# Two-layer transformer trunk: windowed attention, gated feed-forward, adaptive layer norms

A Trainium2 kernel in Tile, and a series of changes to it. Each change is traced through the code, then its result is given.

The kernel keeps 1152 tokens as nine 128-token tiles and holds their transposed activations in `H` as a high and a low float32r part, so a full matrix product with `H` takes three TensorE passes into PSUM. In each layer `attention` works through heads and `ffn` ends in `down`, which accumulates numbered products in PSUM banks and finishes each token tile with `tail`. For layer 0 a row is normalised, and its tail then transposes it, applies the next layer's affine and writes that tile's columns of `H`. The generator `kv` begins layer 1's value projection inside `down` and is run to its end in `attention`. Semaphores are generated from the traced reads and writes of each buffer, while pools with `bufs=1` such as `w0p` and `x2p` hand one slot from tile to tile.

## The inputs

The reference program's inputs, by name, type and shape:

~~~text
x_prompt: float32 [1, 1024, 1024]
x_sample: float32 [8, 16, 1024]
c_prompt: float32 [1, 1024]
c_sample: float32 [8, 1024]
cache_a_k: float32 [1, 8, 128, 4, 64]
cache_a_v: float32 [1, 8, 128, 4, 64]
cache_b_k: float32 [8, 256, 16, 64]
cache_b_v: float32 [8, 256, 16, 64]
state_conv: float32 [2, 8, 2, 5632]
w_ada: float32 [2, 1024, 6144]
b_ada: float32 [2, 6144]
ln_g: float32 [2, 2, 1024]
ln_b: float32 [2, 2, 1024]
w_qkv_a: float32 [1, 1024, 1536]
w_o_a: float32 [1, 1024, 1024]
sinks_a: float32 [1, 16]
t5_table: float32 [32, 16]
w_ada_kv: float32 [1024, 2048]
b_ada_kv: float32 [2048]
w_kv_b: float32 [1024, 2048]
w_q_b: float32 [1, 1024, 1024]
w_o_b: float32 [1, 1024, 1024]
relpos_b: float32 [1, 16, 257]
w_up: float32 [2, 1024, 5632]
conv_w: float32 [2, 3, 5632]
conv_b: float32 [2, 5632]
w_down: float32 [2, 2816, 1024]
~~~

## The kernel

This version passes the check below. Parts that the changes do not touch are left out, as marked.

~~~python
import math
from contextlib import ExitStack
import numpy as np
import concourse.bass as bass
import concourse.tile as tile
from concourse import mybir
from concourse.masks import make_identity
F32 = mybir.dt.float32
F32R = mybir.dt.float32r
AF = mybir.ActivationFunctionType
ALU = mybir.AluOpType
D = 1024
NT = 9
TOK = 1152
FF = 2816
NFF = 22
BLK = ((0, 384), (384, 384), (768, 384))
ALPHA = 4.0 ** 0.25
SCALE = 0.125
EPS = 1e-5
NP = (10, 6)
SB = ([0, 1, 2, 3], [0, 1, 2, 3])
TB = ([5, 6], [5, 6])
OB = ([7], [7])
LAG = (3, 2)
VT = (0, 3, 6, 7)
NB = ((0, 5, 0, 320), (5, 9, 320, 576))
LV = ((0, 1, 2, 8, 3, 4, 5, 6, 7), (0, 1, 2, 6, 7, 8, 3, 4, 5))
NK = NFF // 2
NPL = 2
KEEP = (4, 6)
TAILS = ({1: 8}, {0: 0, 2: 1, 5: 2, 8: 3}, {})
BGA = 0.6
BGF = 1.3
QAT = {}
# ... lines 36 to 40 left out
OAT = {51: (0, 1, 2), 52: (3,), 53: (4,), 54: (5,), 55: (6,)}
CAT = {52: 0, 53: 1, 54: 2, 55: 3, 56: 4, 57: 5, 58: 6}
WAT = {52: 0, 54: 1, 56: 3, 59: 2}
ITEMS = [24 + 3 * k for k in range(8)] + [51 + (3 * k) // 2 for k in range(8)]
EL = "p"
VA = ()
BIG = 1e30
# ... lines 48 to 52 left out
    def next(self):
        if self.first:
            return self.first.pop(0)
        r = self.items[self.i % len(self.items)]
        self.i += 1
        return r
class Arena:
    def __init__(self, t, base=0):
        self.t = t
        self.o = base
# ... lines 63 to 66 left out
    def ring(self, k, n):
        return Ring([self.take(n) for _ in range(k)])
# ... lines 69 to 71 left out
    def __init__(self, c, a, h):
        self.c, self.a, self.h = c, a, h
        self.p = []
class Pair:
    def __init__(self, head, g, half):
        self.head = head
        self.g = g
# ... lines 79 to 81 left out
class Trunk:
    def __init__(self, ctx, tc, I, O):
# ... lines 84 to 88 left out
        mem = ctx.enter_context(tc.tile_pool(name="mem", bufs=1))
        psp = ctx.enter_context(tc.tile_pool(name="psp", bufs=1, space=bass.MemoryType.PSUM))
        dr = ctx.enter_context(tc.tile_pool(name="dr", bufs=1, space=bass.MemoryType.DRAM))
        self.x2p = ctx.enter_context(tc.tile_pool(name="x2p", bufs=1))
        self.w0p = ctx.enter_context(tc.tile_pool(name="w0p", bufs=1))
        self.x1p = ctx.enter_context(tc.tile_pool(name="x1p", bufs=1))
        self.H = mem.tile([128, 2, 8, TOK], F32R, name="H")
        NW = 3
        wh = mem.tile([128, NW, 1024], F32R, name="wh")
        wl = mem.tile([128, NW, 1024], F32R, name="wl")
        ws = mem.tile([128, 2, 1024], F32, name="ws")
# ... lines 100 to 104 left out
        self.X2 = self.x2p.tile([128, 4608], F32R, name="x2r", tag="x2")
        self.NF = 12672
        self.F = mem.tile([128, self.NF], F32, name="F")
        C = mem.tile([128, 1830], F32, name="C")
# ... lines 109 to 119 left out
        self.PS = psp.tile([128, 8, 512], F32, name="PS")
        R = (256, 1024)
        self.kH = [dr.tile([2, R[l], 1024], F32, name=f"kH{l}") for l in range(2)]
        self.kS = [dr.tile([R[l], 128], F32, name=f"kS{l}") for l in range(2)]
        self.vH = [dr.tile([1024, R[l] // 64, 128], F32, name=f"vH{l}") for l in range(2)]
        self.vS = [dr.tile([128, R[l]], F32, name=f"vS{l}") for l in range(2)]
        self.oN = dr.tile([7, 128, 1024], F32, name="oN")
        self.oSD = dr.tile([4, 128, 128], F32, name="oSD")
        self.rD = [dr.tile([16, 1024], F32, name=f"rD{l}") for l in range(2)]
        self.xd = [dr.tile([TOK, D], F32, name=f"xd{i}") for i in range(3)]
        self.hmD = dr.tile([NT, 128, 1024], F32, name="hmD")
        self.hD = dr.tile([NT, 128, 1024], F32, name="hD")
        self.actD = dr.tile([NFF, 128, TOK], F32, name="actD")
        self.actS = dr.tile([NK, 2, 128, 1024], F32, name="actS")
        self.wT = [dr.tile([NK, 2, 128, 1024], F32, name=f"wT{l}") for l in range(2)]
        self.gd = dr.tile([4, 9, D], F32, name="gd")
        self.ea = dr.tile([16, 384], F32, name="ea")
        self.eb = dr.tile([16, 768], F32, name="eb")
        self.ska = dr.tile([16, 128 * 384], F32, name="ska")
        self.skb = dr.tile([16, 128 * 768], F32, name="skb")
# ... lines 140 to 142 left out
    def take_w0(self, dt):
        t = self.w0p.tile([128, 2048], dt, name="w0r" if dt == F32R else "w0f", tag="w0")
        self.w0 = (t[:, 0:1024], t[:, 1024:2048])
        if dt == F32R:
            self.wslots[0] = self.w0
    def bank(self, i):
        return self.PS[:, i]
# ... lines 150 to 157 left out
    def eng(self, e):
        return self.nc.vector if e == "v" else self.nc.gpsimd
    def split(self, src, hi, lo, eh, el):
        self.copy(eh, hi, src)
        self.eng(el).tensor_sub(lo, src, hi.bitcast(F32))
    def wload(self, src, eh="a", el="p", dst=None):
        s = self.ws.next()
        self.nc.sync.dma_start(s, src)
        h, l = dst or self.wring.next()
        self.split(s, h, l, eh, el)
        self.step(self.bgrate)
        return h, l
# ... lines 170 to 234 left out
    def affine(self, gi, v0, ln=None, e="p"):
        E = self.eng(e)
        t = self.gbr.next()
        G, B = t[:, 0:72], t[:, 72:144]
        sh = self.adaT[:, v0[0] * 72 : v0[0] * 72 + 72]
        sc = self.adaT[:, v0[1] * 72 : v0[1] * 72 + 72]
        E.tensor_scalar_add(G, sc, 1.0)
        if ln is None:
            E.tensor_copy(B, sh)
        else:
            g = self.lnT[:, ln * 16 : ln * 16 + 8].unsqueeze(2).to_broadcast([128, 8, 9])
            b = self.lnT[:, ln * 16 + 8 : ln * 16 + 16].unsqueeze(2).to_broadcast([128, 8, 9])
            G3 = G.rearrange("p (c r) -> p c r", r=9)
            B3 = B.rearrange("p (c r) -> p c r", r=9)
            E.tensor_mul(B3, G3, b)
            E.tensor_add(B, B, sh)
            E.tensor_mul(G3, G3, g)
        return G.rearrange("p (c r) -> p c r", r=9), B.rearrange("p (c r) -> p c r", r=9)
# ... lines 253 to 262 left out
    def mmT(self, w, out, s0, n):
        H = self.H
# ... lines 265 to 272 left out
    def mmX(self, out, t0, ws, kn, n):
        H = self.H
        i = 0
        for j, w in enumerate(ws):
            for p, a in ((1, 0), (0, 1), (0, 0)):
                for k in range(kn):
# ... lines 279 to 285 left out
                    i += 1
    def kproj(self, l, c, w, banks, tmp):
        for bi, (s0, n) in enumerate(BLK):
            ps = self.bank(banks.next())
            self.mmT(w, ps, s0, n)
            self.kstore(l, c, bi, ps, tmp)
    def kstore(self, l, c, bi, ps, tmp):
# ... lines 293 to 309 left out
        if n > m:
            nc.sync.dma_start(self.kS[l][rows, :], t[:, m:n])
    def vproj(self, l, qs, banks, tmp, cut=NT):
        ws = [[self.wload(self.I[("wv0", "wv1")[l]][q, i]) for i in range(2)] for q in qs]
        for part in (LV[l][:cut], LV[l][cut:]):
            for q, w in zip(qs, ws):
                for t in part:
                    self.vtile(l, q, t, w, banks, tmp)
    def vtile(self, l, q, t, w, banks, tmp):
        nc = self.nc
        o0 = (896, 512)[l]
        cs = slice(q * 256, q * 256 + 256)
        ps = self.bank(banks.next())
        self.mmX(ps, t * 128, w, 4, 256)
        hl, v = tmp.next()
        v = v[:, 0:256]
        ts = slice(t * 128, t * 128 + 128)
        if t < 8:
            h4 = hl[:, 0:512].rearrange("p (h i d) -> p h i d", i=2, d=64)
            p3 = ps[:, 0:256].rearrange("p (h d) -> p h d", d=64)
            nc.scalar.copy(h4[:, :, 0, :], p3)
            nc.vector.tensor_sub(h4[:, :, 1, :], p3, h4[:, :, 0, :].bitcast(F32))
            nc.sync.dma_start(
                self.vH[l][ts, 4 * q : 4 * q + 4, :], hl[:, 0:512].bitcast(F32).rearrange("p (h d) -> p h d", d=128)
            )
        if t * 128 >= o0:
            nc.scalar.copy(v, ps[:, 0:256])
            nc.sync.dma_start(self.O[("va", "vb")[l]][t * 128 - o0 : t * 128 - o0 + 128, cs], v)
        if t == 8:
            nc.sync.dma_start(self.vS[l][:, cs], v)
    def attention(self, l, wk):
        nc, I = self.nc, self.I
        back = (1, 4)[l]
        W = (back + 1) * 128
        P0 = (128, 256)[l]
        KS = P0 + 16
        if l == 0:
            self.X1 = self.x1p.tile([128, 9216], F32R, name="xa", tag="x1")
        xa = Arena(self.X1)
        khi = [xa.take(1024) for _ in range(2)]
        klo = [xa.take(1024), self.wslots[3][1]]
        vst = [xa.take(1024).rearrange("p (k d) -> p k d", d=128) for _ in range(2)]
        qst = [[xa.take(1024) for _ in range(2)] for _ in range(2)]
        def qs(c, a, r, t0, n):
            if c == 7:
                return self.H[r, a, 7, t0 : t0 + n]
            return qst[c % 2][a][r, t0 : t0 + n]
        x2 = Arena(self.X2)
        pts = [(x2.take(512), x2.take(512)) for _ in range(3)]
        pts += [(w[:, 0:512], w[:, 512:1024]) for w in (*self.wslots[2], self.wslots[3][0])]
        pts = Ring(pts)
        rb = self.X2[:, 3840:4352].bitcast(F32)
        fa = Arena(self.F)
        sKt = fa.take(2176)
# ... lines 364 to 369 left out
        pring = Ring([pall[:, i * W : (i + 1) * W] for i in range(NP[l])])
        bias = fa.ring(2, W)
        sa, sc = (fa, fa) if l == 0 else (Arena(self.adaT[:, 0:720]), Arena(self.cT))
        pTs = sa.take(384)
        osm = sc.take(128)
        rl = sc.take(128)
        L = fa.take(128)
        M = sa.take(128) if l == 0 else None
# ... lines 378 to 384 left out
        E = self.ska if l == 0 else self.skb
        EW = 384 if l == 0 else 768
        HS = 128 * EW
        kH, kS, vH, vS = self.kH[l], self.kS[l], self.vH[l], self.vS[l]
        def head_of(c, a):
            return 8 * (c // 4) + 4 * a + c % 4 if l == 0 else 2 * c + a
        kvb = Ring(list(SB[l]))
        ka = Arena(self.F, 10368 if l == 0 else 0)
        kvt = Ring([(self.X2[:, i * 768 : i * 768 + 768], ka.take(384)) for i in (0, 3, 1, 4, 2, 5)])
        if l == 0:
            for bi, (s0, n) in enumerate(BLK):
                for c in range(2):
                    ps = self.bank(2 * bi + c)
                    self.mmT_part(wk[c], ps, s0, n, 1)
                    self.kstore(0, c, bi, ps, kvt)
        if l == 0:
            self.vproj(0, (0,), kvb, kvt)
            self.skew(0)
        else:
            for _ in self.kvrun:
                pass
        nc.gpsimd.memset(qbd[0:64, :, :, 1, :], 0.0)
        nc.gpsimd.memset(qbd[64:128, :, :, 0, :], 0.0)
        self.wring = Ring(self.wslots[0:2])
        sbt = []
        base = E[0:1, :]
        for p in range(2):
            t = sb.next()[:, 0:KS]
            o0 = base.offset + 8 * p * HS + (127 if l == 0 else 383)
            if l:
# ... lines 415 to 422 left out
        def kload(c, a):
            row = c * 128 + 64 * a
            kh, kl = kH[0, row : row + 64, :], kH[1, row : row + 64, :]
            for t, k in ((khi[a], kh), (klo[a], kl)):
                for b in range(2):
# ... lines 428 to 431 left out
        def qblock(c, bi, w):
# ... lines 433 to 436 left out
            if n > m:
                for a in range(2):
                    r = slice(64 * a, 64 * a + 64)
                    nc.scalar.activation(
                        qbd[r, c, :, a, :],
                        ps[r, m:n].rearrange("p (s q) -> p s q", q=16),
                        AF.Copy,
                        scale=-SCALE,
                    )
            for a in range(2):
                r = slice(64 * a, 64 * a + 64)
                o = slice(64 - 64 * a, 128 - 64 * a)
                hi = qs(c, a, r, s0, m)
                nc.scalar.activation(hi, ps[r, 0:m], AF.Copy, scale=-SCALE)
                nc.vector.scalar_tensor_tensor(
                    qs(c, a, o, s0, m), ps[r, 0:m], -SCALE, hi.bitcast(F32), op0=ALU.mult, op1=ALU.subtract
                )
        qw = {}
        def qload(c):
            qw[c] = self.wload(I[("wq0", "wq1")[l]][c])
# ... lines 457 to 501 left out
        def weigh(x):
            who = {}
            for i, (_, k0) in enumerate(x.p):
                for kt in range(k0, 4 * x.h + i + 1):
                    who.setdefault(kt, []).append(i)
            left = sorted(who, key=lambda k: -len(who[k]))
            x.groups = []
            while left:
                t = self.bank(tbk.next())
                n, group = 0, []
                for kt in list(left):
                    if n + len(who[kt]) <= 4:
                        left.remove(kt)
                        group.append((kt, who[kt][0], n, len(who[kt])))
                        for i in who[kt]:
                            p, k0 = x.p[i]
                            nc.tensor.transpose(
                                t[:, n * 128 : n * 128 + 128], p[:, (kt - k0) * 128 : (kt - k0) * 128 + 128], self.ident
                            )
                            n += 1
                ph, pl = pts.next()
                w = n * 128
                nc.scalar.copy(ph[:, 0:w], t[:, 0:w])
                nc.vector.tensor_sub(pl[:, 0:w], t[:, 0:w], ph[:, 0:w].bitcast(F32))
                x.groups.append((group, (pl, ph)))
# ... lines 527 to 582 left out
        def oload(c):
            nc.sync.dma_start(oview(c)[1].bitcast(F32), self.oN[c] if c < 6 else self.oSD.rearrange("c p t -> p c t"))
# ... lines 585 to 617 left out
        def item_scores(x):
            item_load(x)
            p, s = x.p, x.s
            S = self.bank(sbk.next())
# ... lines 622 to 693 left out
        for c in range(8):
            for a in range(2):
                head = Head()
                head.c, head.a = c, a
                for h in range(2):
                    half = Half(c, a, h)
                    halves.append(half)
                    work += [Pair(head, g, half) for g in (2 * h, 2 * h + 1)]
        def finish(k):
            x = halves[k]
            values(x)
            if x.h:
                c, a = x.c, x.a
                if l == 1 and c < 7:
                    kload(c + 1, a)
                elif l == 0 and c == 3:
                    kload(1, a)
# ... lines 711 to 721 left out
        for i, x in enumerate(work):
# ... lines 723 to 735 left out
            self.step(BGA)
            if not self.bg and len(sbk.items) == 4:
                sbk.items = [0, 1, 2, 3, 4]
            for _ in range(ITEMS.count(i)):
                steps += items.pop(0)
            for _ in range(min(len(steps), 1 + (len(steps) > 4) + (len(steps) > 8))):
                steps.pop(0)()
            if i in CAT:
                ocast(CAT[i])
            for c in OAT.get(i, ()):
                oload(c)
            if i in WAT:
                self.woload(l, WAT[i])
        assert not items
        for f in steps:
            f()
        sums(halves[-1])
        weigh(halves[-1])
        for k in range((len(work) - 2 - lag) // 2 + 1, len(halves)):
            finish(k)
    def kv(self, hv, vv):
        nc, I, O, H, F = self.nc, self.I, self.O, self.H, self.F
        S = [F[:, o : o + 512] for o in (0, 512, 1024)]
        us = Ring([F[:, o : o + 1170] for o in (1536, 2706)])
        body = [self.w2[a][:, 1:3].rearrange("p s c -> p (s c)") for a in range(2)]
        def T1(p, ks, n):
            m = NB[n][3] - NB[n][2]
            if ks.start < 3:
                return body[p][:, 0:1728].rearrange("p (k n) -> p k n", k=3)[:, ks, NB[n][2] : NB[n][3]]
            x = self.wslots[1][p][:, 512 : 512 + m] if n else body[p][:, 1728 : 1728 + m]
            return x.unsqueeze(1)
        T1S = F[:, 6180:8484].rearrange("p (k t i) -> p k t i", k=4, i=64)
        p1s = [F[:, 8484:8804], F[:, 8804:9060]]
        hl = [F[:, o : o + 1024].bitcast(F32R) for o in (9060, 10084)]
        hv, vv = Ring(hv), Ring(vv)
        def vload(ch, slots):
            return [self.wload(I["wv1"][ch, j], el="v", dst=d) for j, d in enumerate(slots)]
        def vtile(ch, t, w, bank):
            ps = self.bank(bank)
            self.mmX(ps, t * 128, w, 2, 512)
            ts = slice(t * 128, t * 128 + 128)
            if t < 8:
                h = hv.next()
                h4 = h.rearrange("p (h i d) -> p h i d", i=2, d=64)
                p3 = ps.rearrange("p (h d) -> p h d", d=64)
                nc.scalar.copy(h4[:, :, 0, :], p3)
                nc.vector.tensor_sub(h4[:, :, 1, :], p3, h4[:, :, 0, :].bitcast(F32))
                nc.sync.dma_start(
                    self.vH[1][ts, 8 * ch : 8 * ch + 8, :], h.bitcast(F32).rearrange("p (h d) -> p h d", d=128)
                )
            if t >= 4:
                v = vv.next()
                cs = slice(ch * 512, ch * 512 + 512)
                nc.scalar.copy(v, ps)
                nc.sync.dma_start(O["vb"][t * 128 - 512 : t * 128 - 384, cs], v)
                if t == 8:
                    nc.sync.dma_start(self.vS[1][:, cs], v)
        w0, w1, w2, w3 = self.wslots
        w = vload(0, (w1, w0, w2, w3))
        banks = Ring([5, 6, 7, 0, 1, 2])
        order = (0, 1, 2, 3, 8, 4, 5, 6, 7)
        raws = Ring([F[:, o : o + 1024] for o in (2048, 3072, 4096, 5120)])
        for t in order[0:5]:
            vtile(0, t, w, banks.next())
            yield
        X2 = self.X2
        TT = self.tviews() + [T1]
        last = self.wslots[2:4] + [(X2[:, o : o + 1024], X2[:, o + 1024 : o + 2048]) for o in (0, 2048)]
        hv, vv = Ring([F[:, o : o + 1024].bitcast(F32R) for o in (0, 1024)]), Ring([F[:, o : o + 512] for o in (11108, 11620)])
        for t in order[5:]:
            vtile(0, t, w, banks.next())
        self.tsums(raws, order, T1S, TT)
        def kout(c, u):
            rows = slice(c * 128, c * 128 + 128)
            hi, lo = hl
            nc.scalar.copy(hi, u[:, 2:1026])
            nc.vector.tensor_sub(lo, u[:, 2:1026], hi.bitcast(F32))
            for x, t in enumerate((hi, lo)):
                nc.sync.dma_start(self.kH[1][x, rows, :], t.bitcast(F32))
            nc.sync.dma_start(O["kb"][rows, :], u[:, 514:1154])
            nc.sync.dma_start(self.kS[1][rows, :], u[:, 1026:1154])
        sub = Ring(self.subslots(self.wslots[0:2]).items[0:3])
        narrow = self.ws
        wide = Ring(narrow.items + [F[:, o : o + 1024] for o in (3876, 4900)])
        for m in range(4):
# ... lines 821 to 824 left out
            def after(i, q, m=m, ug=ug):
                if q == 4:
                    kout(2 * m + 1, ug)
            self.products(sa, sg, ua, ug, S, p1s, sub, TT, after, {0: "first", 3: "last"}.get(m))
            kout(2 * m, ua)
        self.ws = Ring(narrow.items + [F[:, o : o + 1024] for o in (6180, 11108)])
        w = vload(1, last)
        hv = Ring(hl)
        self.ws = narrow
        banks = Ring([6, 7, 0, 1, 2, 3, 4, 5])
        for t in range(NT):
            vtile(1, t, w, banks.next())
        hmring = Ring([F[:, o : o + 1024] for o in (7204, 3876, 4900, 5924)])
        self.load_hm(hmring, self.affine(4, (8, 9), 1))
    def load_hm(self, ring, aff):
        nc = self.nc
        G, B = aff
        for t in range(NT):
            s = ring.next()
            nc.sync.dma_start(s, self.hmD[t])
            s3 = s.rearrange("p (c t) -> p c t", t=128)
            if t < 8:
                for c in range(8):
                    nc.scalar.activation(s3[:, c, :], s3[:, c, :], AF.Identity, bias=B[:, c, 0:1], scale=G[:, c, 0:1])
            else:
                self.sample_affine(s3, s3, G, B, 0, 8, "v")
            sl = slice(t * 128, t * 128 + 128)
            self.split(s3, self.H[:, 0, :, sl], self.H[:, 1, :, sl], "a", "v")
    def ln_region(self):
# ... lines 854 to 867 left out
        self.ya = Ring([y[:, i * 384 : i * 384 + 384] for i in range(3)])
        self.zt = fa.take(1024)
        assert fa.o <= self.NF, fa.o
    def ln_consts(self, l, i):
        self.ln_gates(l, i)
        self.ln_rows(l, i)
    def ln_gates(self, l, i):
        nc = self.nc
        g = self.gd[2 * l + i]
        nc.sync.dma_start(self.gateP, bass.AP(g.tensor, g.offset, [[0, 128], [1, D]]))
        nc.sync.dma_start(self.gateS, bass.AP(g.tensor, g.offset + D, [[D, 8], [0, 16], [1, D]]))
    def ln_rows(self, l, i):
        nc = self.nc
        ln = (2 * l + i) * 2
        for t, k in ((self.lng, ln), (self.lnb, ln + 1)):
            s = self.I["ln"][k : k + 1, :]
            nc.sync.dma_start(t, bass.AP(s.tensor, s.offset, [[0, 128], [1, D]]))
    def rsqrt(self, r, v):
        nc = self.nc
        nc.scalar.activation(r, v, AF.Sqrt)
        nc.vector.reciprocal(r, r)
        t = self.sm.next()[:, 0:1]
        nc.vector.tensor_scalar(t, r, r, v, op0=ALU.mult, op1=ALU.mult)
        nc.vector.tensor_scalar(t, t, -0.5, 1.5, op0=ALU.mult, op1=ALU.add)
        nc.vector.tensor_mul(r, r, t)
    def stats(self, x):
        nc = self.nc
        st = self.st.next()
        for h in range(2):
            nc.vector.bn_stats(st[:, h * 6 : h * 6 + 6], x[:, h * 512 : h * 512 + 512])
        mv, rr = self.sm.next(), self.sm.next()
        nc.vector.bn_aggr(mv, st.rearrange("p (h s) -> p h s", s=6))
        v, r = rr[:, 0:1], rr[:, 1:2]
        nc.vector.tensor_scalar_add(v, mv[:, 1:2], EPS)
        self.rsqrt(r, v)
        return mv[:, 0:1], r
    def norm_last(self, t, x, s, ydst, junk):
        nc = self.nc
        nc.vector.tensor_scalar_mul(s, s, -1.0 / D)
        rr, mm = self.sm.next(), self.sm.next()
        v, r, m = rr[:, 0:1], rr[:, 1:2], mm[:, 0:1]
        nc.scalar.activation(junk, x, AF.Square, bias=s, accum_out=v)
        nc.vector.tensor_scalar(v, v, 1.0 / D, EPS, op0=ALU.mult, op1=ALU.add)
        self.rsqrt(r, v)
        if t in VT:
            nc.vector.scalar_tensor_tensor(x, x, s, self.lng, op0=ALU.add, op1=ALU.mult)
            nc.vector.scalar_tensor_tensor(x, x, r, self.lnb, op0=ALU.mult, op1=ALU.add)
        else:
            nc.vector.tensor_mul(m, s, r)
            nc.scalar.activation(x, x, AF.Identity, bias=m, scale=r)
            nc.gpsimd.tensor_mul(x, x, self.lng)
            nc.vector.tensor_add(x, x, self.lnb)
        nc.sync.dma_start(ydst[t * 128 : t * 128 + 128, :], x)
    def norm_rows(self, x):
        mean, r = self.stats(x)
        m = self.sm.next()[:, 0:1]
        self.nc.vector.tensor_scalar(m, mean, r, -1.0, op0=ALU.mult, op1=ALU.mult)
        self.nc.scalar.activation(x, x, AF.Identity, bias=m, scale=r)
    def norm_tail(self, t, x, xdst, aff, save, tb, eh, er, xrr, hfr, el="v", va=(), hdst=None, na=False):
        nc = self.nc
        if not na:
            mean, r = self.stats(x)
            nc.vector.tensor_scalar(x, x, mean, r, op0=ALU.subtract, op1=ALU.mult)
        sl = slice(t * 128, t * 128 + 128)
        if aff is not None:
            G, B = aff
            if save:
                zt = self.zt
            h3 = hfr.next().rearrange("p (c t) -> p c t", t=128)
            for hf in range(2):
                ps = self.bank(tb.next())
                for c in range(4):
                    nc.tensor.transpose(
                        ps[:, c * 128 : c * 128 + 128], x[:, (hf * 4 + c) * 128 : (hf * 4 + c) * 128 + 128], self.ident
                    )
                if t < 8:
                    for c in range(4):
                        cc = hf * 4 + c
                        src = ps[:, c * 128 : c * 128 + 128]
                        if cc in va:
                            nc.vector.tensor_scalar(
                                h3[:, cc, :], src, G[:, cc, 0:1], B[:, cc, 0:1], op0=ALU.mult, op1=ALU.add
                            )
                        else:
                            nc.scalar.activation(h3[:, cc, :], src, AF.Identity, bias=B[:, cc, 0:1], scale=G[:, cc, 0:1])
                else:
                    self.sample_affine(h3[:, hf * 4 : hf * 4 + 4, :], ps.rearrange("p (c t) -> p c t", t=128), G, B, hf * 4, 4, "v")
                if save:
                    nc.scalar.copy(zt[:, hf * 512 : hf * 512 + 512], ps)
            self.split(h3, self.H[:, 0, :, sl], self.H[:, 1, :, sl], eh, el)
            if hdst is not None:
                nc.sync.dma_start(hdst[t].rearrange("p (c t) -> p c t", t=128), h3)
            if save:
                nc.sync.dma_start(self.hmD[t], zt)
        xr = xrr.next() if xrr else x
        self.eng(er[0]).tensor_mul(xr, x, self.lng)
        self.eng(er[1]).tensor_add(xr, xr, self.lnb)
        nc.sync.dma_start(xdst[sl, :], xr)
    def sample_affine(self, dst, src, G, B, c0, nc_, e):
        E = self.eng(e)
# ... lines 968 to 978 left out
    def woload(self, l, i):
        X1, X2 = self.X1, self.X2
        loc = ((5120, 6144), (7168, 8192), (0, 2048), (3072, 1024))
        loc = [tuple(X1[:, o : o + 1024] for o in p) for p in loc]
        loc = self.wslots[0:2] + loc + [self.wslots[2], (X1[:, 4096:5120], X2[:, 0:1024])]
        self.wo[i] = self.wload(self.I[("wo0", "wo1")[l]][i // 4, i % 4], el="ppppvvvv"[i], dst=loc[i])
        return self.wo[i]
    def out_proj(self, l, xsrc, xdst, aff):
        nc, I, H = self.nc, self.I, self.H
        w = [self.wo[i] if i in self.wo else self.woload(l, i) for i in range(8)]
# ... lines 989 to 998 left out
        def half(t, hf):
            acc[t, hf] = self.bank(mb.next())
            self.mmX(acc[t, hf], t * 128, (w0, w1)[hf], 2, 512)
# ... lines 1002 to 1014 left out
    def tsums(self, ring, order, T1S, TT):
        nc = self.nc
        E = nc.vector if len(TT) == 4 else nc.gpsimd
        for t in order:
            s = ring.next()
            nc.sync.dma_start(s, self.hD[t])
            s4 = s.rearrange("p (c h i) -> p c h i", h=2, i=64)
            b11, b12, b21, b22 = s4[:, 0:4, 0], s4[:, 0:4, 1], s4[:, 4:8, 0], s4[:, 4:8, 1]
            x1 = T1S[:, :, t, :]
            E.tensor_sub(x1, b12, b11)
            E.tensor_sub(b12, b22, b12)
            nc.vector.tensor_sub(b22, b22, x1)
            nc.vector.tensor_sub(b21, b21, b22)
            c = slice(64 * t, 64 * t + 64)
            for src, (hi, lo) in zip((b22, b12, b21), TT):
                self.split(src, hi[:, :, c], lo[:, :, c], "a", "v")
            if len(TT) == 4:
                n = t // 5
                c = slice(64 * t - 320 * n, 64 * t - 320 * n + 64)
                for ks in (slice(0, 3), slice(3, 4)):
                    hi, lo = (TT[3](p, ks, n)[:, :, c] for p in range(2))
                    self.split(T1S[:, ks, t, :], hi, lo, "a", "v")
        if len(TT) == 3:
            H5 = self.H.rearrange("p a c (t h i) -> p a c t h i", h=2, i=64)
            self.split(T1S, H5[:, 0, 0:4, :, 1, :], H5[:, 1, 0:4, :, 1, :], "a", "v")
    def tviews(self):
        X1, X2 = self.X1, self.X2
        TT = [(X1[:, 0:2304], X1[:, 2304:4608]), (X1[:, 4608:6912], X1[:, 6912:9216]), (X2[:, 0:2304], X2[:, 2304:4608])]
        return [[x.rearrange("p (k n) -> p k n", k=4) for x in t] for t in TT]
    def products(self, sa, sg, ua, ug, S, p1s, sub, TT, after, when=None):
# ... lines 1045 to 1059 left out
        E = nc.gpsimd
# ... lines 1061 to 1119 left out
    def subslots(self, ws):
        return Ring([tuple(w[i][:, h * 512 : h * 512 + 512] for i in range(2)) for w in ws for h in range(2)])
    def ffn(self, l, xsrc, xdst, affs):
# ... lines 1123 to 1130 left out
        def wb(i):
            return cw[:, :, i : i + 1].to_broadcast([128, 44, 8])
# ... lines 1133 to 1143 left out
        TT = self.tviews()
# ... lines 1145 to 1147 left out
        UB = ((0, 384), (380, 388), (764, 388))
        def tapper(cc):
            def tap(o, u, i):
                nc.vector.scalar_tensor_tensor(o, u, cw[:, cc, i : i + 1], o, op0=ALU.mult, op1=ALU.add)
# ... lines 1152 to 1158 left out
        def rows(j, gg, src):
            uo = self.uo[gg].rearrange("p (j s r) -> p j s r", s=9, r=2)
            nc.scalar.copy(uo[:, j % 11], src.rearrange("p (s q) -> p s q", q=16)[:, :, 0:2])
            if j % 11 == 10:
                nc.sync.dma_start(O["conv"][l, gg, j // 11], self.uo[gg])
# ... lines 1164 to 1219 left out
        def plain(j):
# ... lines 1221 to 1227 left out
            gated(j, *y)
        sub = self.subslots(self.wslots[1:4])
        def spair(j):
            sa, sg = self.ws.next(), self.ws.next()
# ... lines 1232 to 1235 left out
            def after(i, q):
# ... lines 1237 to 1242 left out
                if q == 4:
                    y.append(ygate[j % 2])
                    conv_row(ug, j, 1, y[0])
            self.products(sa, sg, ua, ug, (S1, S2, S3), p1s, sub, TT, after, "first" if j == NPL else None)
            ya = yact
            conv_row(ua, j, 0, ya)
# ... lines 1249 to 1251 left out
        for j in range(NPL):
            plain(j)
        self.take_w0(F32)
        self.ws = wide
        if l == 0:
            self.bg = [self.ada(g, 7, wide) for g in (3, 4, 5, 6)]
        self.tsums(Ring([F[:, 1536:2560], F[:, 8700:9724], F[:, 11644:12668]]), (0, 1, 2, 3, 4, 8, 5, 6, 7), T1S, TT)
        for u in us.items:
            nc.gpsimd.memset(u[:, 0:2], 0.0)
# ... lines 1261 to 1268 left out
        self.ws = narrow
        self.down(l, xsrc, xdst, affs, act_sums)
    def down(self, l, xsrc, xdst, affs, act_sums):
        nc, I, F, H = self.nc, self.I, self.F, self.H
        ws = self.wslots
        def quad(x):
            return [x[:, i * 512 : i * 512 + 512] for i in range(4)]
        X2 = self.x2p.tile([128, 4608], F32, name="x2f", tag="x2")
        q5, u4 = quad(F[:, 0:2048]), quad(F[:, 2048:4096])
        c11, p1 = quad(X2[:, 0:2048]), quad(X2[:, 2048:4096])
        cs = [self.w0[0][:, o : o + 512] for o in (0, 512)]
        self.hf = F[:, 5120:6144]
        self.gateS, self.gateP = F[:, 6272:7296], F[:, 7296:8320]
        self.zt = zt = F[:, 9344:10368]
        self.lng, self.lnb = F[:, 10368:11392], F[:, 11392:12416]
        narrow = self.ws
        fa, fb = F[:, 4096:5120], F[:, 8320:9344]
        homes = {8: fa, 0: fb, 1: self.w0[1], 2: fa, 3: fb, 4: X2[:, 0:1024], 5: X2[:, 2048:3072], 6: fa, 7: fb}
        xs = {}
        def rows(*ts):
            for t in ts:
                xs[t] = self.residual(t, xsrc, Ring([homes[t]]))
        raws = [w[:, i * 512 : i * 512 + 512] for w in [self.w0[1]] + narrow.items for i in range(2)]
        early = Ring(raws + [F[:, o : o + 512] for o in (0, 512, 1024)])
        late = Ring(raws)
# ... lines 1294 to 1296 left out
        more = [(H[:, 0, c, 512:1024], H[:, 1, c, 512:1024]) for c in range(8)]
        hfr = Ring([self.hf, self.gateS])
        wdn, wT, actD, actS = I["wdn"][l], self.wT[l], self.actD, self.actS
        lo_half, hi_half = slice(0, 512), slice(512, 1024)
# ... lines 1301 to 1306 left out
        def act(src, sample=None):
# ... lines 1308 to 1310 left out
            nc.sync.dma_start(raw[:, 0:512], src)
            if sample is not None:
                nc.sync.dma_start(raw[:, 512:640], sample)
            self.split(raw, hi, lo, "a", "v")
            return hi, lo
        def mm(ps, a, i, w, first, last):
            for c, (p, q) in enumerate(((1, 0), (0, 1), (0, 0))):
                self.downmm = nc.tensor.matmul(
# ... lines 1319 to 1321 left out
                    start=first and c == 0,
                    stop=last and c == 2,
                    skip_group_check=True,
                ).ins
        def prompt(j, n):
            return actD[j][:, n]
        def sample(j):
            return actD[j][:, 1024:1152]
        def fetch(q, m):
# ... lines 1331 to 1348 left out
            return a, w, w2 or w
        def product(q, banks, bs=None, new=True, keep=0, hook=None):
            for m in range(NK - keep):
                a, w, w2 = fetch(q, m)
                for i in range(4):
                    mm(self.bank(banks[i]), a, i, w, new and m == 0, m == NK - 1)
                if bs is not None:
                    mm(self.bank(bs), a, 4, w2, q in (1, 5) and m == 0, q in (2, 6) and m == NK - 1)
                if hook:
                    hook(m)
        def gate(dst, src, t, hf):
            g = (self.gateP if t < 8 else self.gateS)[:, hf * 512 : hf * 512 + 512]
            nc.vector.tensor_mul(dst, src, g)
        heads = {}
        def head(t):
            if t == 8:
                parts = cs
            elif t < 4:
                parts = [c11[t], p1[t]]
                gate(p1[t], p1[t], t, 1)
            else:
                parts = [q5[t - 4], u4[t - 4]]
            x = row = xs.pop(t)
            sm = self.sm.next() if l else None
            heads[t] = row, sm
            if l:
                nc.scalar.mul(x, x, ALPHA)
            for hf in range(2):
                n = slice(hf * 512, hf * 512 + 512)
                if l:
                    nc.vector.tensor_tensor_reduce(
                        out=row[:, n],
                        in0=x[:, n],
                        in1=parts[hf],
                        scale=1.0,
                        scalar=sm[:, 0:1] if hf else 0.0,
                        op0=ALU.add,
                        op1=ALU.add,
                        accum_out=sm[:, hf : hf + 1],
                    )
                else:
                    nc.vector.scalar_tensor_tensor(row[:, n], x[:, n], ALPHA, parts[hf], op0=ALU.mult, op1=ALU.add)
            if not l:
                self.norm_rows(row)
        def tail(t):
            if t not in heads:
                head(t)
            row, sm = heads.pop(t)
            if l:
                self.norm_last(t, row, sm[:, 1:2], xdst, self.zt)
            else:
                tb = Ring([1, 2] if t == 8 else [5, 6] if t < 4 else [3, 4])
                self.zt = rings[0].next()
                self.norm_tail(t, row, xdst, aff, True, tb, "a", "pv", None, rings[1], EL, VA, self.hD, True)
        A, B = (0, 1, 2, 3), (5, 6, 7, 0)
        def start(m):
            if m == 2:
                act_sums()
            if m == 6:
                with self.tc.issue_after(self.downmm):
                    self.ln_gates(l, 1)
                    self.ln_rows(l, 1)
        rings = None
        product(1, A, 4, hook=start)
        aff = affs()
        for i in range(4):
            nc.scalar.copy(p1[i], self.bank(A[i]))
        product(2, A, 4, new=False)
        for i in range(4):
            gate(c11[i], self.bank(A[i]), i, 0)
        gate(cs[0], self.bank(4), 8, 0)
        product(5, B, 4)
# ... lines 1421 to 1425 left out
        gate(cs[1], self.bank(4), 8, 1)
        def tails(k):
            def hook(m):
                if m in TAILS[k]:
                    t = TAILS[k][m]
                    tail(t)
                    rows(*{0: (3,), 1: (4, 5), 2: (6,), 3: (7,)}.get(t, ()))
            return hook
        subs = Ring(subs.items + more)
        rings = Ring([zt]), Ring([self.hf])
        rows(8, 0)
        product(3, B, new=False, hook=tails(0))
        for i in range(4):
            nc.vector.tensor_add(p1[i], self.bank(B[i]), p1[i])
        C, E = (1, 2, 3, 4), (7, 0, 1, 2)
        rings = Ring([zt, self.w0[0]]), hfr
        rows(1, 2)
        product(7, C, hook=tails(1))
        rings = Ring([zt]), hfr
        for i in range(4):
            nc.vector.tensor_add(u4[i], self.bank(C[i]), u4[i])
            nc.vector.tensor_sub(q5[i], u4[i], q5[i])
            gate(u4[i], u4[i], 4 + i, 1)
        keep = KEEP[l]
        subs = Ring(subs.items[0 : NK - len(more)] + more if l == 0 else subs.items)
        product(4, E, keep=keep, hook=tails(2))
        kept = [(m, fetch(4, m)) for m in range(NK - keep, NK)]
        for i in range(4):
            for m, (a, w, _) in kept:
                mm(self.bank(E[i]), a, i, w, False, m == NK - 1)
            nc.vector.tensor_sub(q5[i], q5[i], self.bank(E[i]))
            gate(q5[i], q5[i], 4 + i, 0)
            if l:
                tail(4 + i)
            else:
                head(4 + i)
        if not l:
            self.take_w0(F32R)
            ev = [X2[:, o : o + 1024].bitcast(F32R) for o in (1024, 3072)], [X2[:, 4096:4608]]
            self.kvrun = self.kv(*ev)
            next(self.kvrun)
            for i in range(4):
                next(self.kvrun)
                tail(4 + i)
        self.ws = narrow
        if not l:
            self.X2 = self.x2p.tile([128, 4608], F32R, name="x2r", tag="x2")
            self.wring = Ring(ws)
    def tables(self):
        nc, I = self.nc, self.I
        f = self.F[:, 8192:9216]
        nc.sync.dma_start(f[0:32, 0:384], I["onehot"])
        nc.sync.dma_start(f[0:32, 384:400], I["t5"])
        ps = self.bank(6)
        nc.tensor.matmul(ps[0:16, 0:384], f[0:32, 384:400], f[0:32, 0:384], start=True, stop=True)
        nc.vector.tensor_scalar_mul(f[0:16, 400:784], ps[0:16, 0:384], -1.0)
        nc.sync.dma_start(self.ea, f[0:16, 400:784])
# ... lines 1483 to 1495 left out
    def skew(self, l):
        e, sk, w = ((self.ea, self.ska, 384), (self.eb, self.skb, 768))[l]
        src = e[0:1, :]
        self.nc.sync.dma_start(
            sk.rearrange("h (q w) -> h q w", w=w), bass.AP(src.tensor, src.offset, [[w, 16], [0, 128], [1, w]])
        )
    def load(self, dst, src):
        self.tc.keep_in_program_order(self.nc.sync.dma_start(dst, src))
    def ada_half(self, h, bank, ring, row, t):
        nc = self.nc
        ps = self.bank(bank)
        for k in range(8):
            w = ring.next()
            self.load(w, self.I["adaw"][0, k, h])
            for j in range(4):
# ... lines 1511 to 1517 left out
                )
            yield
        with self.tc.high_priority():
            nc.vector.tensor_add(row[:, 0:256], ps[:, 0:256], row[:, 256:512])
            for i in range(2):
                nc.tensor.transpose(ps[:, i * 128 : i * 128 + 128], row[:, i * 128 : i * 128 + 128], self.ident)
            dst = self.adaT[:, 0:144].rearrange("p (w h c i r) -> p h i w c r", w=2, h=2, c=2, i=2)
            src = ps[:, 0:256].rearrange("p (i w c r) -> p i w c r", i=2, w=2, c=2)
# ... lines 1526 to 1530 left out
    def first_h(self, t, x3, bi, h):
        nc = self.nc
        G, B = (t[:, o : o + 72].rearrange("p (c r) -> p c r", r=9) for o in (0, 72))
# ... lines 1534 to 1542 left out
    def opening(self):
# ... lines 1544 to 1548 left out
        x1 = self.x1p.tile([128, 9216], F32, name="x1in", tag="x1")
# ... lines 1550 to 1611 left out
OUTS = {
# ... lines 1613 to 1619 left out
def program(tc, I, O):
    with ExitStack() as ctx:
        Trunk(ctx, tc, I, O).build()
# ... lines 1623 to 1630 left out
def head_order():
    return [8 * (c // 4) + 4 * a + c % 4 for c in range(8) for a in range(2)]
def layout(x):
# ... lines 1634 to 1654 left out
    def cols(w):
        return c(w.reshape(8, 128, -1, 128).transpose(2, 1, 0, 3).reshape(-1, 128, 1024))
    def quarters(w):
        n = w.shape[1] // 256
        return c(w.reshape(2, 4, 128, n, 256).transpose(3, 0, 2, 1, 4).reshape(n, 2, 128, 1024))
    def halves(w):
        return c(w.reshape(4, 2, 128, 2, 512).transpose(3, 0, 2, 1, 4).reshape(2, 4, 128, 1024))
# ... lines 1662 to 1685 left out
    z["sinkH"] = c(np.tile(sk[ho], (128, 1)))
# ... lines 1687 to 1708 left out
def kernel(**inputs):
# ... lines 1710 to 1714 left out
    I = {
        k: nc.dram_tensor(f"in_{k}_dram", v.shape, mybir.dt.from_np(v.dtype), kind="ExternalInput").ap()
        for k, v in z.items()
    }
    O = {k: nc.dram_tensor(f"out_{k}_dram", s, F32, kind="ExternalOutput").ap() for k, s in OUTS.items()}
# ... lines 1720 to 1724 left out
~~~

## The check

Each version is built for the chip and then run in the instruction-level simulator with its race detector on. The run must end, and the outputs must be finite and agree with the reference within bounds. A version can fail by a data race (a PSUM bank conflict among them), a semaphore race, a deadlock, NaN or inf, wrong values, a read of memory that it has not written, or a refusal by the build. The simulator fills memory that was never written with NaN and refuses most reads of bytes that still belong to an earlier tile. Tile gives a tile its slot at its first write; tiles of one tag take their slots in the order in which the code first writes them, while other ready work may be reordered; a deadlock over slots is found when the kernel is built.

## Change 1, to the kernel above

~~~diff
--- before.py
+++ after.py
@@ -797,7 +797,7 @@
         raws = Ring([F[:, o : o + 1024] for o in (2048, 3072, 4096, 5120)])
         for t in order[0:5]:
             vtile(0, t, w, banks.next())
-            yield
+        yield
         X2 = self.X2
         TT = self.tviews() + [T1]
         last = self.wslots[2:4] + [(X2[:, o : o + 1024], X2[:, o + 1024 : o + 2048]) for o in (0, 2048)]
@@ -918,15 +918,14 @@
             nc.gpsimd.tensor_mul(x, x, self.lng)
             nc.vector.tensor_add(x, x, self.lnb)
         nc.sync.dma_start(ydst[t * 128 : t * 128 + 128, :], x)
-    def norm_rows(self, x):
-        mean, r = self.stats(x)
-        m = self.sm.next()[:, 0:1]
-        self.nc.vector.tensor_scalar(m, mean, r, -1.0, op0=ALU.mult, op1=ALU.mult)
-        self.nc.scalar.activation(x, x, AF.Identity, bias=m, scale=r)
     def norm_tail(self, t, x, xdst, aff, save, tb, eh, er, xrr, hfr, el="v", va=(), hdst=None, na=False):
         nc = self.nc
-        if not na:
-            mean, r = self.stats(x)
+        mean, r = self.stats(x)
+        if na:
+            m = self.sm.next()[:, 0:1]
+            nc.vector.tensor_scalar(m, mean, r, -1.0, op0=ALU.mult, op1=ALU.mult)
+            nc.scalar.activation(x, x, AF.Identity, bias=m, scale=r)
+        else:
             nc.vector.tensor_scalar(x, x, mean, r, op0=ALU.subtract, op1=ALU.mult)
         sl = slice(t * 128, t * 128 + 128)
         if aff is not None:
@@ -1279,7 +1278,7 @@
         cs = [self.w0[0][:, o : o + 512] for o in (0, 512)]
         self.hf = F[:, 5120:6144]
         self.gateS, self.gateP = F[:, 6272:7296], F[:, 7296:8320]
-        self.zt = zt = F[:, 9344:10368]
+        self.zt = F[:, 9344:10368]
         self.lng, self.lnb = F[:, 10368:11392], F[:, 11392:12416]
         narrow = self.ws
         fa, fb = F[:, 4096:5120], F[:, 8320:9344]
@@ -1359,8 +1358,7 @@
         def gate(dst, src, t, hf):
             g = (self.gateP if t < 8 else self.gateS)[:, hf * 512 : hf * 512 + 512]
             nc.vector.tensor_mul(dst, src, g)
-        heads = {}
-        def head(t):
+        def tail(t):
             if t == 8:
                 parts = cs
             elif t < 4:
@@ -1369,8 +1367,7 @@
             else:
                 parts = [q5[t - 4], u4[t - 4]]
             x = row = xs.pop(t)
-            sm = self.sm.next() if l else None
-            heads[t] = row, sm
+            sm = self.sm.next()
             if l:
                 nc.scalar.mul(x, x, ALPHA)
             for hf in range(2):
@@ -1388,12 +1385,6 @@
                     )
                 else:
                     nc.vector.scalar_tensor_tensor(row[:, n], x[:, n], ALPHA, parts[hf], op0=ALU.mult, op1=ALU.add)
-            if not l:
-                self.norm_rows(row)
-        def tail(t):
-            if t not in heads:
-                head(t)
-            row, sm = heads.pop(t)
             if l:
                 self.norm_last(t, row, sm[:, 1:2], xdst, self.zt)
             else:
@@ -1432,16 +1423,16 @@
                     rows(*{0: (3,), 1: (4, 5), 2: (6,), 3: (7,)}.get(t, ()))
             return hook
         subs = Ring(subs.items + more)
-        rings = Ring([zt]), Ring([self.hf])
+        rings = Ring([self.zt]), Ring([self.hf])
         rows(8, 0)
         product(3, B, new=False, hook=tails(0))
         for i in range(4):
             nc.vector.tensor_add(p1[i], self.bank(B[i]), p1[i])
         C, E = (1, 2, 3, 4), (7, 0, 1, 2)
-        rings = Ring([zt, self.w0[0]]), hfr
+        rings = Ring([self.zt, self.w0[0]]), hfr
         rows(1, 2)
         product(7, C, hook=tails(1))
-        rings = Ring([zt]), hfr
+        rings = Ring([self.zt]), hfr
         for i in range(4):
             nc.vector.tensor_add(u4[i], self.bank(C[i]), u4[i])
             nc.vector.tensor_sub(q5[i], u4[i], q5[i])
@@ -1457,15 +1448,12 @@
             gate(q5[i], q5[i], 4 + i, 0)
             if l:
                 tail(4 + i)
-            else:
-                head(4 + i)
         if not l:
             self.take_w0(F32R)
             ev = [X2[:, o : o + 1024].bitcast(F32R) for o in (1024, 3072)], [X2[:, 4096:4608]]
             self.kvrun = self.kv(*ev)
             next(self.kvrun)
             for i in range(4):
-                next(self.kvrun)
                 tail(4 + i)
         self.ws = narrow
         if not l:
~~~

The change folds `head` and `norm_rows` into `tail` and `norm_tail`, builds `rings` from `self.zt`, and makes `kv` yield once after its first five `vtile` calls. Two things are to be checked: whether the buffer `self.zt` names when the last `rings` is built stays usable through the tails after `take_w0(F32R)`, and whether those five `vtile` calls read only `H` columns already written.

`TAILS[1]` runs tails 0 to 3, and each takes `self.zt = rings[0].next()` from `Ring([self.zt, self.w0[0]])`. The fourth leaves `self.zt` at the old `self.w0[0]`, so `Ring([self.zt])` gives that F32 tile to tails 4 to 7. `take_w0(F32R)` makes a new tile of tag `w0`. With `bufs=1` it gets the slot at its first write, in `vload(0, (w1, w0, w2, w3))`, once the tails have released the old tile.

The tails need nothing behind that write. They transpose in banks 3 and 4, while the five `vtile` calls use 5, 6, 7, 0, 1. Their rows lie in `X2[:, 0:1024]`, `X2[:, 2048:3072]`, `fa` and `fb`; `ev` uses X2 columns 1024 to 2047 and 3072 to 4607. So the tails are ready work that can go ahead of the waiting write, and the slot is freed.

`order[0:5]` is 0, 1, 2, 3, 8. Tails 8 and 0 to 3 wrote those `H` columns in the hooks of products 3 and 7, traced before `self.kv(*ev)`. Tails 4 to 7 write columns 512 to 1023, which none of the five reads.

Verdict: it passes the check.

Result: the version passed the check.

## Change 2, on top of change 1

~~~diff
--- before.py
+++ after.py
@@ -792,8 +792,8 @@
                     nc.sync.dma_start(self.vS[1][:, cs], v)
         w0, w1, w2, w3 = self.wslots
         w = vload(0, (w1, w0, w2, w3))
-        banks = Ring([5, 6, 7, 0, 1, 2])
-        order = (0, 1, 2, 3, 8, 4, 5, 6, 7)
+        banks = Ring([2, 3, 4, 5, 6, 7])
+        order = (0, 1, 2, 6, 7, 8, 3, 4, 5)
         raws = Ring([F[:, o : o + 1024] for o in (2048, 3072, 4096, 5120)])
         for t in order[0:5]:
             vtile(0, t, w, banks.next())
~~~

The change gives the first `vtile` pass in `kv` a different list of PSUM banks and a different tile `order`, which `tsums` shares. Two things are to be checked: whether the bank ring keeps each `vtile` result apart from the banks that `product` and `tail` use around it, and whether each tile in `order[0:5]` has its `H` columns written before `vtile` reads them.

`Ring([2, 3, 4, 5, 6, 7])` gives banks 2, 3, 4, 5, 6 to tiles 0, 1, 2, 6, 7. Tails 4 to 7 transpose in banks 3 and 4 and are traced after these calls. So tail 4's transposes must follow the matmuls and evacuations of tiles 1 and 2.

Those matmuls read `w`, whose second pair lies in the tile from `take_w0(F32R)`. Pool `w0p` has one slot, still held by the F32 tile. Tails 0 to 3 alternated over `Ring([self.zt, self.w0[0]])`, so `Ring([self.zt])` now names the old `self.w0[0]`, and tail 4's `nc.scalar.copy` into `zt` writes it. The new tile's first write waits for the old tile's release, the release for that copy, the copy for the transposes, the transposes for tile 1's matmuls, and those for the new tile. The circle closes.

`order[0:5]` also holds 6 and 7, whose `H` columns 768 to 1023 get their new values from tails traced after these reads. That second fault would corrupt values, but the deadlock stops the build before anything runs.

Verdict: it deadlocks.

Result: the version deadlocked.

~~~text
DeadlockException: Deadlock detected!
Tile w0r_11785 (needed by I-11790, InstTensorCopy from kernel.py::153) is waiting for a slot of tag 'w0' of pool 'w0p' (bufs=1); all of that tag's slots are held by w0f_4846.
If the tiles on a line above must be live at the same time, raise bufs= for their tag or give some of them another tag.
  line 1708, in kernel: with tile.TileContext(nc, schedule_with_timeline_sim=True) as tc:
~~~

## Change 3, to the kernel above

~~~diff
--- before.py
+++ after.py
@@ -1397,9 +1397,8 @@
             if l:
                 self.norm_last(t, row, sm[:, 1:2], xdst, self.zt)
             else:
-                tb = Ring([1, 2] if t == 8 else [5, 6] if t < 4 else [3, 4])
-                self.zt = rings[0].next()
-                self.norm_tail(t, row, xdst, aff, True, tb, "a", "pv", None, rings[1], EL, VA, self.hD, True)
+                tb = Ring([3, 4]) if 4 <= t < 8 else Ring([5, 6])
+                self.norm_tail(t, row, xdst, aff, True, tb, "a", "vv", None, hfr, EL, VA, self.hD)
         A, B = (0, 1, 2, 3), (5, 6, 7, 0)
         def start(m):
             if m == 2:
@@ -1408,7 +1407,6 @@
                 with self.tc.issue_after(self.downmm):
                     self.ln_gates(l, 1)
                     self.ln_rows(l, 1)
-        rings = None
         product(1, A, 4, hook=start)
         aff = affs()
         for i in range(4):
~~~

The change gives `tail` other transpose banks for tile 8, a fixed `self.zt`, the `hfr` ring, vector-engine scaling, and a `norm_tail` call without `na`. Two things are to be checked: whether rows already passed through `norm_rows` keep correct values through the statistics in `norm_tail`, and whether the banks in `tb` hold no open accumulation when each tail's transposes write them.

For layer 0 `head` ends in `self.norm_rows(row)`, and `norm_tail` with `na` false then computes `stats` on that row and normalises again. The row already has mean near 0 and variance near 1, so the second pass scales it by 1 to within about `EPS`. This place holds.

`TAILS[0]` is `{1: 8}`: tail 8 runs in the hook of `product(3, B, new=False, hook=tails(0))` after step m = 1. `B` is (5, 6, 7, 0), and `product(5, B, 4)` opened sums there earlier. The new `tb` for tile 8 is `Ring([5, 6])`. Its four 128-column transposes per bank cover all 512 columns of banks 5 and 6, so the partial sums are replaced.

With `new=False` no matmul of product 3 has `start` set. The Trainium skill's PSUM page says such a matmul adds where the written-bit is set and overwrites where it is clear; neither restores the lost terms. Steps 2 to 10 finish on damaged sums, and `nc.vector.tensor_add(p1[i], self.bank(B[i]), p1[i])` carries them into `p1[0]` and `p1[1]`, the second column halves of tiles 0 and 1. The output is wrong.

Verdict: it gives wrong values.

Result: the version gave wrong values.

~~~text
output 0 (1, 1024, 1024): relative error 1.758e-01 (under 2e-2 is asked for); farthest at (0, 186, 915): 2.49079966545105 for -0.8004317879676819
output 1 (8, 16, 1024): relative error 6.128e-07 (under 2e-2 is asked for); farthest at (2, 10, 1020): -2.188098430633545 for -2.1880948543548584
output 2 (1, 1, 128, 4, 64): relative error 6.022e-07 (under 2e-2 is asked for); farthest at (0, 0, 25, 1, 52): 3.3239550590515137 for 3.3239493370056152
output 3 (1, 1, 128, 4, 64): relative error 6.002e-07 (under 2e-2 is asked for); farthest at (0, 0, 8, 3, 1): -1.1409590244293213 for -1.1409636735916138
output 4 (1, 512, 16, 64): relative error 2.709e-06 (under 2e-2 is asked for); farthest at (0, 454, 11, 11): -4.0290327072143555 for -4.029050350189209
[cut]
~~~

## Change 4, on top of change 1

~~~diff
--- before.py
+++ after.py
@@ -401,8 +401,7 @@
             self.vproj(0, (0,), kvb, kvt)
             self.skew(0)
         else:
-            for _ in self.kvrun:
-                pass
+            self.kv(Ring([self.F[:, o : o + 1024] for o in (7204, 3876, 4900, 5924)]))
         nc.gpsimd.memset(qbd[0:64, :, :, 1, :], 0.0)
         nc.gpsimd.memset(qbd[64:128, :, :, 0, :], 0.0)
         self.wring = Ring(self.wslots[0:2])
@@ -753,7 +752,7 @@
         weigh(halves[-1])
         for k in range((len(work) - 2 - lag) // 2 + 1, len(halves)):
             finish(k)
-    def kv(self, hv, vv):
+    def kv(self, hmring):
         nc, I, O, H, F = self.nc, self.I, self.O, self.H, self.F
         S = [F[:, o : o + 512] for o in (0, 512, 1024)]
         us = Ring([F[:, o : o + 1170] for o in (1536, 2706)])
@@ -765,9 +764,12 @@
             x = self.wslots[1][p][:, 512 : 512 + m] if n else body[p][:, 1728 : 1728 + m]
             return x.unsqueeze(1)
         T1S = F[:, 6180:8484].rearrange("p (k t i) -> p k t i", k=4, i=64)
+        TT = self.tviews() + [T1]
         p1s = [F[:, 8484:8804], F[:, 8804:9060]]
         hl = [F[:, o : o + 1024].bitcast(F32R) for o in (9060, 10084)]
-        hv, vv = Ring(hv), Ring(vv)
+        vv = Ring([F[:, o : o + 512] for o in (11108, 11620)])
+        X2 = self.X2
+        last = self.wslots[2:4] + [(X2[:, o : o + 1024], X2[:, o + 1024 : o + 2048]) for o in (0, 2048)]
         def vload(ch, slots):
             return [self.wload(I["wv1"][ch, j], el="v", dst=d) for j, d in enumerate(slots)]
         def vtile(ch, t, w, bank):
@@ -797,7 +799,7 @@
         raws = Ring([F[:, o : o + 1024] for o in (2048, 3072, 4096, 5120)])
         for t in order[0:5]:
             vtile(0, t, w, banks.next())
-        yield
+            yield
         X2 = self.X2
         TT = self.tviews() + [T1]
         last = self.wslots[2:4] + [(X2[:, o : o + 1024], X2[:, o + 1024 : o + 2048]) for o in (0, 2048)]
@@ -834,7 +836,6 @@
         banks = Ring([6, 7, 0, 1, 2, 3, 4, 5])
         for t in range(NT):
             vtile(1, t, w, banks.next())
-        hmring = Ring([F[:, o : o + 1024] for o in (7204, 3876, 4900, 5924)])
         self.load_hm(hmring, self.affine(4, (8, 9), 1))
     def load_hm(self, ring, aff):
         nc = self.nc
@@ -1448,16 +1449,12 @@
             gate(q5[i], q5[i], 4 + i, 0)
             if l:
                 tail(4 + i)
-        if not l:
-            self.take_w0(F32R)
-            ev = [X2[:, o : o + 1024].bitcast(F32R) for o in (1024, 3072)], [X2[:, 4096:4608]]
-            self.kvrun = self.kv(*ev)
-            next(self.kvrun)
-            for i in range(4):
-                tail(4 + i)
+        for i in range(0 if l else 4):
+            tail(4 + i)
         self.ws = narrow
         if not l:
             self.X2 = self.x2p.tile([128, 4608], F32R, name="x2r", tag="x2")
+            self.take_w0(F32R)
             self.wring = Ring(ws)
     def tables(self):
         nc, I = self.nc, self.I
~~~

The change calls `kv` from `attention` with a ring for `load_hm`, drops the start of `kv` from `down`, moves `take_w0(F32R)` later, and puts the `yield` inside the `vtile` loop. Two things are to be checked: whether the call `self.kv(...)` in `attention` executes the body of `kv`, and whether `hv` is bound when `vtile` first uses it.

The body of `kv` still holds a `yield`, now inside `for t in order[0:5]:`, so a call only creates a generator. In `attention` the layer-1 branch is the bare statement `self.kv(Ring(...))`. Nothing stores or iterates the result, so no line of the body is traced: no `vload`, no `vtile`, no `tsums`, no `kout`, no `load_hm`.

`kout` is where layer 1's keys are stored, through `nc.sync.dma_start(self.kH[1][x, rows, :], t.bitcast(F32))`. Without it that DRAM tile is never written. `attention` continues: `finish` calls `kload(c + 1, a)`, whose `kh` is `kH[0, row : row + 64, :]`. Those 64 rows of 1024 hold the simulator's fill for unwritten memory, NaN.

`vtile` calls `hv.next()` when `t < 8`, and both assignments of `hv` come after the first loop, whose first tile is 0. Run as ordinary code, the body would stop there on an unbound name. This second fault is not reached, because the body never starts.

Verdict: it produces NaN or inf.

Result: the version produced NaN or inf.

~~~text
NonfiniteError: kH1_86 has 65536 nan elements, 100%
~~~

## Change 5, on top of change 1

~~~diff
--- before.py
+++ after.py
@@ -401,8 +401,7 @@
             self.vproj(0, (0,), kvb, kvt)
             self.skew(0)
         else:
-            for _ in self.kvrun:
-                pass
+            self.kv(Ring([self.F[:, o : o + 1024] for o in (7204, 3876, 4900, 5924)]))
         nc.gpsimd.memset(qbd[0:64, :, :, 1, :], 0.0)
         nc.gpsimd.memset(qbd[64:128, :, :, 0, :], 0.0)
         self.wring = Ring(self.wslots[0:2])
@@ -753,7 +752,7 @@
         weigh(halves[-1])
         for k in range((len(work) - 2 - lag) // 2 + 1, len(halves)):
             finish(k)
-    def kv(self, hv, vv):
+    def kv(self, hmring):
         nc, I, O, H, F = self.nc, self.I, self.O, self.H, self.F
         S = [F[:, o : o + 512] for o in (0, 512, 1024)]
         us = Ring([F[:, o : o + 1170] for o in (1536, 2706)])
@@ -765,9 +764,12 @@
             x = self.wslots[1][p][:, 512 : 512 + m] if n else body[p][:, 1728 : 1728 + m]
             return x.unsqueeze(1)
         T1S = F[:, 6180:8484].rearrange("p (k t i) -> p k t i", k=4, i=64)
+        TT = self.tviews() + [T1]
         p1s = [F[:, 8484:8804], F[:, 8804:9060]]
         hl = [F[:, o : o + 1024].bitcast(F32R) for o in (9060, 10084)]
-        hv, vv = Ring(hv), Ring(vv)
+        vv = Ring([F[:, o : o + 512] for o in (11108, 11620)])
+        X2 = self.X2
+        last = self.wslots[2:4] + [(X2[:, o : o + 1024], X2[:, o + 1024 : o + 2048]) for o in (0, 2048)]
         def vload(ch, slots):
             return [self.wload(I["wv1"][ch, j], el="v", dst=d) for j, d in enumerate(slots)]
         def vtile(ch, t, w, bank):
@@ -792,17 +794,11 @@
                     nc.sync.dma_start(self.vS[1][:, cs], v)
         w0, w1, w2, w3 = self.wslots
         w = vload(0, (w1, w0, w2, w3))
+        hv = Ring([F[:, o : o + 1024].bitcast(F32R) for o in (0, 1024)])
         banks = Ring([5, 6, 7, 0, 1, 2])
         order = (0, 1, 2, 3, 8, 4, 5, 6, 7)
         raws = Ring([F[:, o : o + 1024] for o in (2048, 3072, 4096, 5120)])
-        for t in order[0:5]:
-            vtile(0, t, w, banks.next())
-        yield
-        X2 = self.X2
-        TT = self.tviews() + [T1]
-        last = self.wslots[2:4] + [(X2[:, o : o + 1024], X2[:, o + 1024 : o + 2048]) for o in (0, 2048)]
-        hv, vv = Ring([F[:, o : o + 1024].bitcast(F32R) for o in (0, 1024)]), Ring([F[:, o : o + 512] for o in (11108, 11620)])
-        for t in order[5:]:
+        for t in order:
             vtile(0, t, w, banks.next())
         self.tsums(raws, order, T1S, TT)
         def kout(c, u):
@@ -1448,16 +1444,12 @@
             gate(q5[i], q5[i], 4 + i, 0)
             if l:
                 tail(4 + i)
-        if not l:
-            self.take_w0(F32R)
-            ev = [X2[:, o : o + 1024].bitcast(F32R) for o in (1024, 3072)], [X2[:, 4096:4608]]
-            self.kvrun = self.kv(*ev)
-            next(self.kvrun)
-            for i in range(4):
-                tail(4 + i)
+        for i in range(0 if l else 4):
+            tail(4 + i)
         self.ws = narrow
         if not l:
             self.X2 = self.x2p.tile([128, 4608], F32R, name="x2r", tag="x2")
+            self.take_w0(F32R)
             self.wring = Ring(ws)
     def tables(self):
         nc, I = self.nc, self.I
~~~

The change makes `kv` an ordinary function called from `attention`, runs its first nine `vtile` calls in one loop, and moves `take_w0(F32R)` after the tails in `down`. Two things are to be checked: whether `TT`, `last` and `self.wslots` name the current tiles when `kv` runs, and whether the `F` ranges of `hv` and `vv` hold no data still needed.

`down` ends layer 0 by assigning the new `self.X2`, then `take_w0(F32R)` sets `self.wslots[0]`. `kv` no longer contains a `yield`, so the call in layer 1's `attention` runs its body. `self.tviews()`, `last` and `w0, w1, w2, w3 = self.wslots` therefore read the attributes after both assignments. Tails 4 to 7 still use the old `w0` tile as `zt`, and tails 4 and 5 the old `X2` for rows, but they are traced before the new tiles are written, so each single slot is handed over without a circle.

`hv` is bound before the first `vtile`, to F columns 0 to 2047; `vv` covers 11108 to 12131. In `down` those columns held `q5` and parts of `lng` and `lnb`, last read by the tails. Within `kv`, `raws` covers 2048 to 6143, `T1S` 6180 to 8483, and `p1s` and `hl` 8484 to 11107, all outside both. `S` and `us` reuse columns below 2048 in `products`, traced after the nine `vtile` calls, and the tracked reads of `F` order those writes. All nine blocks of `H` come from finished tails.

Verdict: it passes the check.

Result: the version passed the check.

## Change 6, on top of change 5

~~~diff
--- before.py
+++ after.py
@@ -830,7 +830,6 @@
         banks = Ring([6, 7, 0, 1, 2, 3, 4, 5])
         for t in range(NT):
             vtile(1, t, w, banks.next())
-        hmring = Ring([F[:, o : o + 1024] for o in (7204, 3876, 4900, 5924)])
         self.load_hm(hmring, self.affine(4, (8, 9), 1))
     def load_hm(self, ring, aff):
         nc = self.nc
@@ -914,14 +913,15 @@
             nc.gpsimd.tensor_mul(x, x, self.lng)
             nc.vector.tensor_add(x, x, self.lnb)
         nc.sync.dma_start(ydst[t * 128 : t * 128 + 128, :], x)
+    def norm_rows(self, x):
+        mean, r = self.stats(x)
+        m = self.sm.next()[:, 0:1]
+        self.nc.vector.tensor_scalar(m, mean, r, -1.0, op0=ALU.mult, op1=ALU.mult)
+        self.nc.scalar.activation(x, x, AF.Identity, bias=m, scale=r)
     def norm_tail(self, t, x, xdst, aff, save, tb, eh, er, xrr, hfr, el="v", va=(), hdst=None, na=False):
         nc = self.nc
-        mean, r = self.stats(x)
-        if na:
-            m = self.sm.next()[:, 0:1]
-            nc.vector.tensor_scalar(m, mean, r, -1.0, op0=ALU.mult, op1=ALU.mult)
-            nc.scalar.activation(x, x, AF.Identity, bias=m, scale=r)
-        else:
+        if not na:
+            mean, r = self.stats(x)
             nc.vector.tensor_scalar(x, x, mean, r, op0=ALU.subtract, op1=ALU.mult)
         sl = slice(t * 128, t * 128 + 128)
         if aff is not None:
@@ -1274,7 +1274,7 @@
         cs = [self.w0[0][:, o : o + 512] for o in (0, 512)]
         self.hf = F[:, 5120:6144]
         self.gateS, self.gateP = F[:, 6272:7296], F[:, 7296:8320]
-        self.zt = F[:, 9344:10368]
+        self.zt = zt = F[:, 9344:10368]
         self.lng, self.lnb = F[:, 10368:11392], F[:, 11392:12416]
         narrow = self.ws
         fa, fb = F[:, 4096:5120], F[:, 8320:9344]
~~~

The change deletes the local `hmring` in `kv`, restores `norm_rows` as a separate method, makes `norm_tail` skip statistics and normalisation under `na`, and adds a local name `zt`. Two things are to be checked: whether the `hmring` passed by `attention` gives `load_hm` the `F` slices it needs, and whether every row that reaches `norm_tail` with `na` true has already been normalised.

`attention` passes a ring over F offsets 7204, 3876, 4900 and 5924, each 1024 wide. The slices end at 8228, 4900, 5924 and 6948, so no two overlap and each matches one `self.hmD[t]` tile. The last `vtile` pass uses `hl`, 9060 to 11107, and `vv`, 11108 to 12131, both outside. Earlier uses of the four slices are traced first on the same `F`, so this place holds.

In layer 0 `tail` forms `row` as `ALPHA` times `x` plus `parts[hf]` and calls `norm_tail` with final argument `True`. In `norm_tail` both `stats` and the scaling now sit under `if not na:`, so they are skipped. `norm_rows` contains that work, but `tail` in the version it starts from has no call to it, and the diff adds none.

The raw sum, with its own mean and variance, is therefore transposed, given the affine, split into `H`, and stored to `hD`, `hmD` and `xdst` for all nine tiles. Layer 1's `kv` projects it into `O["vb"]` and `O["kb"]`, and the rest of layer 1 inherits it. Those values are finite but wrong.

Verdict: it gives wrong values.

Result: the version gave wrong values.

~~~text
output 0 (1, 1024, 1024): relative error 8.287e-02 (under 2e-2 is asked for); farthest at (0, 1019, 252): -0.17357662320137024 for -0.6828058362007141
output 1 (8, 16, 1024): relative error 5.347e-02 (under 2e-2 is asked for); farthest at (3, 11, 982): -0.3471376895904541 for -0.004762457683682442
output 2 (1, 1, 128, 4, 64): relative error 6.022e-07 (under 2e-2 is asked for); farthest at (0, 0, 25, 1, 52): 3.3239550590515137 for 3.3239493370056152
output 3 (1, 1, 128, 4, 64): relative error 6.002e-07 (under 2e-2 is asked for); farthest at (0, 0, 8, 3, 1): -1.1409590244293213 for -1.1409636735916138
output 4 (1, 512, 16, 64): relative error 4.557e-01 (under 2e-2 is asked for); farthest at (0, 347, 11, 36): 6.690450668334961 for 4.620841979980469
[cut]
~~~
